# A change to a kernel

A Trainium2 kernel in raw Bass. Each change is traced through the code before it is run; then its result is given, and at the end why.

## The inputs

From the reference program:

~~~python
D_MODEL = 2048
BATCH = 1
SEQ = 256
DEPTH = 1
CHUNK = 64
D_MIX = D_MODEL
NORM_EPS = 1e-6
DSA_WIDTH = D_MIX // 2
DSA_HEAD_DIM = 128
DSA_HEADS = DSA_WIDTH // DSA_HEAD_DIM
IDX_HEADS = 16
IDX_DIM = 64
TOPK_MAX = 256
ROPE_THETA = 10000.0
RWKV_WIDTH = D_MIX - DSA_WIDTH
RWKV_HEAD_DIM = 64
RWKV_HEADS = RWKV_WIDTH // RWKV_HEAD_DIM
DECAY_LORA = 64
AICL_LORA = 64
GATE_LORA = 160
GN_EPS = 64e-5
N_GROUPS = 4
EXPERTS_PER_GROUP = 4
N_EXPERTS = N_GROUPS * EXPERTS_PER_GROUP
TOP_K_IN_GROUP = 2
D_EXPERT = 512
DSA_SPLITS = (DSA_WIDTH, DSA_WIDTH, DSA_WIDTH, IDX_HEADS * IDX_DIM, IDX_DIM, IDX_HEADS)
RWKV_SPLITS = (RWKV_WIDTH, DECAY_LORA, RWKV_WIDTH, RWKV_WIDTH, AICL_LORA, GATE_LORA)
DSA_COLS = sum(DSA_SPLITS)
RWKV_COLS = sum(RWKV_SPLITS)
IN_COLS = DSA_COLS + RWKV_COLS
MIX_WIDTH = D_MODEL // 2
N_BRANCHES = 3
EPS = 1e-6
CHUNK_2 = 128
GM_WIDTH = MIX_WIDTH
GM_GROUP_CH = 128
GM_GROUPS = GM_WIDTH // GM_GROUP_CH
S5_WIDTH = MIX_WIDTH
S5_GROUP_CH = 16
def setup_inputs(seed=0):
    out = dict(first_inputs(seed))
    for name, value in second_inputs(seed + 1).items():
        if name != "x":
            out[name + "_2"] = value
    return out
def setup_inputs(seed=0):
    import zlib
    import numpy as np
    out = dict(_drawn_inputs(seed))
    spreads = {}
    factors = {'q_gain': 6.494,
     'k_gain': 8.0,
     'k_k': 24.227,
     'ln_x_w': 16.124,
     'ln_x_b': 24.054,
     'b_route_group': 8.0,
     'b_route_expert': 29.539,
     'b_gate_2': 7.335,
     'gm_norm_g_2': 43.128,
     's5_lambda_re_2': 64.0,
     's5_lambda_im_2': 50.304,
     's5_log_dt_2': 51.856,
     's5_b_re_2': 64.0,
     's5_b_im_2': 64.0,
     's5_c_re_2': 64.0,
     's5_c_im_2': 64.0,
     's5_b_glu_2': 200.0,
     'g_ffn': 4.439,
     'gm_b_s_2': 19.545,
     's5_w_glu_2': 17.887,
     'norm1_g_2': 4.545,
     's5_d_2': 3.271,
     'norm2_g_2': 8.0}
    for name, (base, spread) in spreads.items():
        noise = np.random.default_rng([zlib.crc32(name.encode()), seed]).standard_normal(out[name].shape)
        drawn = base * np.exp(spread * noise) if base else spread * noise
        out[name] = __import__('jax').numpy.asarray(drawn.astype(out[name].dtype))
    for name, factor in factors.items():
        out[name] = (out[name] * factor).astype(out[name].dtype)
    return out
~~~

## The kernel

This version passes the check below. Parts that the changes do not touch are left out, as marked.

~~~python
from contextlib import ExitStack
import numpy as np
import concourse.bass as bass
from concourse import mybir
F32 = mybir.dt.float32
F32R = mybir.dt.float32r
ALU = mybir.AluOpType
ACT = mybir.ActivationFunctionType
AX_X = mybir.AxisListType.X
P = 128
T = 256
D = 2048
KT = D // P
MIX = D // 2
MT = MIX // P
CH = 64
NCH = T // CH
TT = T // P
IDX_HEADS = 16
# ... lines 20 to 23 left out
UNIT = 2048
RING = 4
WORK = 27600
PIECE = 2 * UNIT
BANKS = 4
S5_TILES = 32
# ... lines 30 to 42 left out
    for before, x in zip(experts, experts[1:]):
        phases += [(*x, "G"), (*before, "D"), (*x, "U")]
    return [(*phase, k) for phase in phases + [(*experts[-1], "D")] for k in range(4)]
def moe_order():
    large, small = moe_phases([(0, j) for j in range(EPG)]), moe_phases(SMALL)
    mean = sum(matmuls(unit[0]) for unit in large + small) / (len(large) + len(small))
    order, done = [], 0
    while small or large:
# ... lines 51 to 55 left out
        order.append((pick or large).pop(0))
# ... lines 57 to 65 left out
def moe_banks():
    taken, turned, place, before = [0] * BANKS, 0, {}, {}
    small = [0]
    def take(key, bank):
        place[key] = bank, taken[bank]
        taken[bank] += 1
# ... lines 72 to 88 left out
            tiles(*x, "T")
# ... lines 90 to 130 left out
for _name, _cols in [("head64", 128), ("perm128", 128), ("perm64", 128), ("up_strict64", CH), ("up_incl64", CH),
                     ("lo_diag16", CH), ("up_diag16", CH), ("lo_in32", CH), ("lo_in64", CH), ("ident64", CH), ("reset", 256),
# ... lines 133 to 138 left out
def constants():
# ... lines 140 to 150 left out
    chunk = lambda a: np.where(i < CH, a, np.roll(a, -CH, axis=1))[:, 0:CH]
# ... lines 152 to 162 left out
    put("reset", (t % CH != 0)[None, :])
# ... lines 164 to 171 left out
HEADS = slice(0, CH), slice(CH, P)
# ... lines 173 to 196 left out
def pairs_in_order(body, ahead):
    order = [(0, name) for names in ahead.values() for name in names]
    for p in range(MT):
        for name in body:
            order.append((p, name))
            if p + 1 < MT:
                order += [(p + 1, n) for n in ahead.get(name, ())]
    return order
PE_BODY = ["tok", "sco", "ksco", "sq2", "sq4", "sq8", "inv16", "t16", "inv32", "t32", "inv64"] \
    + [f"{s}{c}" for c in range(NCH) for s in "WUZ"] + ["gn1", "gn2"]
PE_RW = pairs_in_order(PE_BODY, {"Z0": ("lora", "kks")})
# ... lines 208 to 219 stand in the diff
def filling():
    upto = []
    for p in range(MT):
        steps = [step for step in PE_RW if max(step[0] - (step[1] not in PE_BODY), 0) == p]
        share = np.cumsum([FILL_FIRST[name] if not p and not r and name in FILL_FIRST else FILL.get(name, 2)
                           for r, name in steps])
# ... lines 226 to 229 left out
def build(nc, A, out):
    ctx = ExitStack()
    with ctx:
        def sb(name, shape):
            return ctx.enter_context(nc.sbuf_tensor(name, shape, F32))
        def sem(name):
            return ctx.enter_context(nc.semaphore(name))
        V = sb("V", [P, NV])
        RS = sb("RS", [P, T])
        SS, MS, RT = sb("SS", [P, 4, TT, 4]), sb("MS", [P, 4, TT]), sb("RT", [P, 4, TT])
        ORD = ctx.enter_context(nc.sbuf_tensor("ORD", [P, NG], mybir.dt.int32))
# ... lines 241 to 248 stand in the diff
            shapes += [(f"work{i}", [P, n]) for i, n in enumerate(pieces)]
            spaced = []
            for i, shape in enumerate(shapes):
                spaced += [(f"gap{i}", [P, GAPS[i - 1]])] if 1 <= i <= len(GAPS) and GAPS[i - 1] else []
                spaced.append(shape)
            return spaced
        def split_memory(kind, suffix, pieces):
            with ExitStack() as c:
                all_of_them = [(n, c.enter_context(nc.sbuf_tensor(n + suffix, shape, kind))) for n, shape in places(pieces)]
                return [tensor for n, tensor in all_of_them if not n.startswith("gap")]
        def split_places(kind, suffix, pieces):
            with ExitStack() as c:
                all_of_them = [(n, c.enter_context(nc.sbuf_tensor(n + suffix, shape, kind))) for n, shape in places(pieces)]
                return [tensor for n, tensor in all_of_them if not n.startswith("gap")][6:]
# ... lines 263 to 270 stand in the diff
            return C[:, CON[name][0]:CON[name][1]]
        def vec(name, i=0):
            return V[:, VEC[name][0] + i:VEC[name][0] + i + 1]
        taken = [0]
        def area(n, at=None):
            if at is not None:
                taken[0] = at
            a = work[:, taken[0]:taken[0] + n]
            taken[0] += n
            assert taken[0] <= WORK, taken[0]
            return a
        def cube(a, n):
            return a.rearrange("p (a b) -> p a b", a=n)
        def rounded_floats(at, n):
            assert at % PIECE + n <= PIECE
            return work_r[at // PIECE][:, at % PIECE:at % PIECE + n]
        def rounded(at, n):
            return cube(rounded_floats(at, n * T), n)
# ... lines 289 to 306 left out
        AR_ = Steps(sem("rwkv_act"), ACT_RW)
        DR = Steps(sem("rwkv_dve"), DVE_RW)
# ... lines 309 to 326 left out
        r_sq, r_ms, r_rt, r_turn, h_hi, h_lo = ([sem(f"residual{q}_{n}") for q in range(4)] for n in (
# ... lines 328 to 348 left out
        R_, K_, V_ = (area(T) for _ in range(3))
        EW, EA, G_, CS, CP, KK2, RN, PIN, PINV, PPREV, AM, KM, BON = (area(T) for _ in range(13))
        AR = area(2 * T).rearrange("p (tt a n) -> p tt a n", tt=TT, a=2)
        BT_, KT_ = area(T), area(T)
        TOK = cube(area(3 * T), 3 * NCH)
        VTOK_, BTOK, KTOK = (TOK[:, NCH * _s:NCH * _s + NCH, :] for _s in range(3))
        MBK = area(2 * T).rearrange("p (c a n) -> p c a n", c=NCH, a=2)
        MKK = area(2 * T).rearrange("p (c a n) -> p c a n", c=NCH, a=2)
        MAB, DA, EE, FF, DT, D2, D2T, Q_ = (cube(area(4 * CH), 4) for _ in range(8))
        TM, GM = D2T, DT
        ZB = cube(area((NCH - 1) * CH), NCH - 1)
        ZP, W_ = area(CH), area(CH)
        U_ = cube(area(NCH * CH), NCH)
        Y_, YC = area(T), area(T)
        ENDS = area(NCH)
        ARD, BTOKD, KTOKD = (cube(area((NCH - 1) * P), NCH - 1) for _ in range(3))
        MKD, QD = (cube(area(NCH * P), NCH) for _ in range(2))
        YSQ, G_IN = KK2, DA.rearrange("p n a -> p (n a)")
        ONES = KT_[:, 0:P]
# ... lines 368 to 380 left out
        MX, NMX, SUM, RSUM = (area(16) for _ in range(4))
        assert taken[0] <= 6 * PIECE
# ... lines 383 to 392 left out
        def slots(t, low=0):
            return XG[:, t * PIECE + low * UNIT:t * PIECE + low * UNIT + UNIT]
        def gathered(k, low=0):
            return XG[:, :].rearrange("p (t n) -> p t n", t=TILES)[:, 0:TILES - low, low * UNIT + k * P:low * UNIT + k * P + P]
        H_HI, H_LO = rounded(0, KT), rounded(PIECE, KT)
        tok = [rounded_floats(5 * PIECE + q * UNIT, UNIT) for q in range(2)] + [yt_r[:, q * UNIT:q * UNIT + UNIT] for q in range(2)]
        TOK_HI = [a[:, 0:1024].rearrange("p (tt n) -> p tt n", tt=TT) for a in tok]
        TOK_LO = [a[:, 1024:2048].rearrange("p (tt n) -> p tt n", tt=TT) for a in tok]
# ... lines 401 to 406 left out
        W_HI_MOE_AT = 5 * PIECE
        SEL_AT = 6 * PIECE
        SEL = cube(rounded_floats(SEL_AT, TT * TILES * P), TT)
        BACK = cube(rounded_floats(SEL_AT + TT * TILES * P, TILES * T), TILES)
        ROUTE, ROUTE_HI, ROUTE_LO = C[:, 0:432], C_r[:, 512:944], C_r[:, 1024:1456]
# ... lines 412 to 414 left out
        G1, G2, G3, GH, GO = (cube(area(TT * NG), TT) for _ in range(5))
        E1, E2, E3, O0, O1 = (cube(area(TT * NE), TT) for _ in range(5))
        m1, m2, m3, pg, v0, v1, vs, KEY = (area(TT) for _ in range(8))
        SIZE, RANK, BASE, ORDF, TOP = (area(NG) for _ in range(5))
        HOT0 = area(TT)
        CMP = cube(area(NG * NG), NG)
        KEYS, C5 = cube(area(TT * NG), TT), cube(area(TT * (EPG + 1)), TT)
        CW0, CW = cube(area(TT * EPG), TT), cube(area(TILES * EPG), TILES)
        COMB = cube(area(TILES * (EPG + 1)), TILES)
        S5IN = cube(area(MT * T, 0), MT)
        UV = cube(area(2 * MT * T), 2 * MT)
# ... lines 426 to 438 stand in the diff
        lab, cd, cda, rot, xr, tr = (area(n) for n in (2048, 2048, 2048, 2048, 1024, 1024))
        LAB = lab.rearrange("p (c b n) -> p c b n", c=2, b=MT)
        CD, CDA = by_tile(cd), by_tile(cda)
        ROT = rot.rearrange("p (b c n) -> p b c n", b=2, c=2)
        BBD, BBD2 = by_tile(lab), by_tile(rot)
# ... lines 444 to 447 left out
        POW = xt[:, 0:2048].rearrange("p (f c i n) -> p f c i n", f=2, c=2, i=S5_TILES)
        PT2 = xt[:, 2048:4096].rearrange("p (c n) -> p c n", c=2)
        PB = PT2[:, :, :].rearrange("p c n -> p (c n)").rearrange("p (c n) -> p c n", c=4)
        GVT = xt[:, 0:2048].rearrange("p (tt n) -> p tt n", tt=TT)
        AVT = xt[:, 2048:4096].rearrange("p (tt n) -> p tt n", tt=TT)
        SPAT = cube(area(MT * P, gates_at + 28 * T), MT)
        SPAT_B = area(MT * P)
        ZS, LN_, SP_, WW = (cube(area(2 * 384), 2) for _ in range(4))
# ... lines 456 to 462 stand in the diff
        YA_LO, YA_HI = rounded(MT * T, MT), rounded(2 * MT * T, MT)
        YC_LO, YC_HI = rounded(3 * MT * T, MT), rounded(0, MT)
        YB = YT[:, 0:MT, :]
        SQF = SQ[:, :, :].rearrange("p a t -> p (a t)")
        DIAG = RS[:, :].rearrange("p (tt n) -> p tt n", tt=TT)
        PARTS = [(("g_ffn", H_HI, H_LO)), ("norm1", YT_r, HT_r), ("norm2", H2_HI, H2_LO)]
# ... lines 469 to 495 left out
        def high_half(h):
# ... lines 497 to 500 left out
            return rounded_floats(6 * PIECE, UNIT // 2) if h // 2 >= V_UNIT else sq_r
# ... lines 502 to 504 left out
        def half_high(act, h):
# ... lines 506 to 509 left out
            act.activation(high_half(h), ring[:, u % RING, c], ACT.Copy).then_inc(w_hi, 1)
# ... lines 511 to 525 left out
        def weights(u):
            return (ring[:, slot(u), :] if slot(u) < RING else C[:, 0:UNIT] if slot(u) == RING else
                    work[:, (2 + LAST) * PIECE - UNIT:(2 + LAST) * PIECE])
# ... lines 529 to 531 left out
        def split_high(act, u, more=0, first=False):
# ... lines 533 to 535 left out
            for h in range(2):
                c = slice(h * UNIT // 2, (h + 1) * UNIT // 2)
                act.activation(w_high(u)[:, c], weights(u)[:, c], ACT.Copy).then_inc(w_hi, 1)
# ... lines 539 to 544 left out
        def four_high(act, dst, src, q):
            act.activation(dst[:, 4 * q:4 * q + 4, :], src[:, 4 * q:4 * q + 4, :], ACT.Copy).then_inc(x_hi, 1)
        def four_low(dve, dst, src, high, q, n):
            c = slice(4 * q, 4 * q + 4)
            dve.wait_ge(x_hi, n + 1)
            dve.tensor_tensor(dst[:, c, :], src[:, c, :], high[:, c, :].bitcast(F32), ALU.subtract).then_inc(x_lo, 1)
        def turned(q, k):
            return PX[:, k // 2 % 3, k % 2 * T:k % 2 * T + T]
        def tile_high(act, q, k):
            weight, high, _ = PARTS[q]
            act.wait_ge(r_turn[q], k // 2 + 1)
            act.activation(high[:, k, :], turned(q, k), ACT.Copy, scale=vec(weight, k)).then_inc(h_hi[q], 1)
# ... lines 557 to 566 left out
        def _(sp):
# ... lines 568 to 599 left out
        def _(pe):
# ... lines 601 to 692 left out
            def act(p, name):
                pe.wait_ge(AR_.sem, AR_.at(p, name))
            def dve(p, name):
                pe.wait_ge(DR.sem, DR.at(p, name))
            def done(mm, p, name):
                mm.then_inc(PR.sem, PR.step(p, name))
                fill(PE_AT[p, name])
            def low_rank(p):
                if p:
                    dve(p - 1, "z0")
# ... lines 703 to 706 left out
                done(pe.matmul(PX[:, 2, T:2 * T], GUP[:, 1, cols], LO[:, 2, :], start=False, stop=True), p, "lora")
                act(p, "kk2")
                done(pe.matmul(PX[:, 3, T:2 * T], con("head64"), KK2, start=True, stop=True), p, "kks")
            def pair(p):
                dve(p, "bt")
                if p:
                    dve(p - 1, "var")
                act(p, "lora")
                pe.matmul(PX[:, 3, T:2 * T], con("head64"), AM, start=True, stop=True)
                for n in range(3 * NCH):
                    src, c = (V_, BT_, KT_)[n // NCH], n % NCH
                    for hs in HEADS:
# ... lines 719 to 741 stand in the diff
                            o = PX[rows, bank, n * CH:n * CH + CH]
                            r = right[rows, n, :] if right is not None else con("ident64")[rows, :]
                            mm = pe.matmul(o, left[rows, n, :], r, start=True, stop=True)
# ... lines 745 to 765 stand in the diff
                    done(four(1, left, Q_), p, "t" + t)
                    act(p, "t" + t)
                    dve(p, "g" + t)
                    done(four(3 if t == "16" else 2, TM, GM), p, "inv32" if t == "16" else "inv64")
                def outputs(c):
                    tt, cs = c // 2, slice(64 * (c % 2), 64 * (c % 2) + 64)
                    y = PX[:, 3, c * CH:c * CH + CH]
                    if c:
                        for hs in HEADS:
                            pe.matmul(y[hs, :], ZB[hs, c - 1, :], AR[hs, tt, 1, cs], start=True, stop=False,
                                      skip_group_check=True)
                    for hs in HEADS:
                        pe.matmul(y[hs, :], U_[hs, c, :], MBK[hs, c, 1, :], start=(c == 0), stop=False, skip_group_check=True)
                    for hs in HEADS:
                        mm = pe.matmul(y[hs, :], VTOK_[hs, c, :], MKK[hs, c, 1, :], start=False, stop=True,
                                       skip_group_check=True)
                    return mm
                for c in range(NCH):
                    if c == 1 and p + 1 < MT:
                        act(p + 1, "lora")
                    if c == 0:
                        dve(p, "q64")
                        pe.wait_ge(s_blocks, 3 * p + 3)
                    else:
                        dve(p, f"z{c - 1}")
                        pe.matmul(PX[:, 0, 0:CH], ARD[:, c - 1, :], ZB[:, c - 1, :], start=True, stop=False)
                    done(pe.matmul(PX[:, 0, 0:CH], MKD[:, c, :], VTOK_[:, c, :], start=(c == 0), stop=True), p, f"W{c}")
                    if c + 1 == NCH:
# ... lines 794 to 796 left out
                    done(pe.matmul(PX[:, 1, 0:CH], QD[:, c, :], W_, start=True, stop=True), p, f"U{c}")
                    act(p, f"U{c}")
                    if c + 1 < NCH:
                        pe.matmul(PX[:, 2, 0:CH], BTOKD[:, c, :], U_[:, c, :], start=True, stop=False)
                        done(pe.matmul(PX[:, 2, 0:CH], KTOKD[:, c, :], VTOK_[:, c, :], start=False, stop=True), p, f"Z{c}")
# ... lines 802 to 808 left out
                done(pe.matmul(PX[:, 0, 0:T], con("head64"), Y_, start=True, stop=True), p, "gn1")
                act(p, "ysq")
                done(pe.matmul(PX[:, 1, 0:T], con("head64"), YSQ, start=True, stop=True), p, "gn2")
# ... lines 812 to 1250 left out
            def block_of_hidden(i, first=False):
                u, use = U0["mlp"], B0["mlp"]
                for t in range(KT):
                    split_unit(u + t, use + t, H2_HI, H2_LO, more=i * 32, free=i * 6,
# ... lines 1255 to 1264 left out
        def _(act):
# ... lines 1266 to 1273 left out
            for k in range(KT):
                act.wait_ge(s_x[k // 4], 16)
                act.activation(HT_r[:, k, :], X0[:, k, :], ACT.Copy, scale=vec("g_mix", k)).then_inc(x_tiles, 1)
            half_high(act, 2)
            half_high(act, 3)
            act.dma_start(C[:, :], A["constants"]).then_inc(s_con, 16)
# ... lines 1280 to 1282 left out
            act.dma_start(LORA, A["lora"]).then_inc(s_lora, 16)
# ... lines 1284 to 1301 left out
            def mix(what, dst):
                m, u = MIX_ORDER.index(what), P1_AT[what]
                act.wait_ge(free_bank(u), u // BANKS + 1)
                act.activation(dst, MBF[:, m % 3, 0:T], ACT.Copy, scale=vec("mu", MU_COL[what])).then_inc(s_mixed, 1)
# ... lines 1306 to 1324 left out
            def pe(p, name):
                round_ahead(p, name)
                act.wait_ge(PR.sem, PR.at(p, name))
            def dve(p, name):
                act.wait_ge(DR.sem, DR.at(p, name))
            def done(ins, p, name):
                ins.then_inc(AR_.sem, AR_.step(p, name))
# ... lines 1332 to 1334 left out
            def low_rank(p):
                pe(p, "lora")
                act.activation(EW, PX[:, 0, T:2 * T], ACT.Tanh, scale=0.5, bias=HALVED[:, p:p + 1])
                act.activation(EA, PX[:, 1, T:2 * T], ACT.Tanh, scale=0.5, bias=HALVED[:, 8 + p:9 + p])
                done(act.activation(G_IN, PX[:, 2, T:2 * T], ACT.Copy), p, "lora")
# ... lines 1340 to 1343 left out
                done(act.activation(PPREV, CP, ACT.Exp, scale=-DECAY), p, "exps")
            def key_norms(p):
                act.activation(SS[:, 3, 0, 0:1], con("ones")[:, 0:1], ACT.Ln)
                dve(p, "kmax")
                link(act.activation(RN, RN, ACT.Ln))
# ... lines 1349 to 1372 stand in the diff
                    pe(p, "t" + t)
                    done(four(TM, 0), p, "t" + t)
                if ahead:
                    mix(("k", p + 1), K_)
                for c in range(NCH):
                    pe(p, f"W{c}")
                    done(act.activation(W_, PX[:, 0, 0:CH], ACT.Copy), p, f"W{c}")
                    pe(p, f"U{c}")
                    done(act.activation(U_[:, c, :], PX[:, 1, 0:CH], ACT.Copy), p, f"U{c}")
# ... lines 1382 to 1390 left out
                done(act.activation(Y_, PX[:, 3, 0:T], ACT.Copy), p, "y")
# ... lines 1392 to 1394 left out
                round_ahead(p, "gn2")
# ... lines 1396 to 1409 left out
            def attention():
# ... lines 1411 to 1429 left out
                def take_v(q):
                    u = V_UNIT + q
                    act.wait_ge(unit_done, u + 1)
                    act.activation(DQ[:, DSA_TILES - LATE + q, :], PG[:, u % BANKS, 0:T],
                                   ACT.Copy).then_inc(free_bank(u), 1)
# ... lines 1435 to 1440 left out
                act.activation(RT[:, 3, :], PX[:, 2, T:T + 64].rearrange("p (tt n) -> p tt n", tt=TT)[:, :, 0], ACT.Copy)
                act.activation(WX, PX[:, 2, 0:T].rearrange("p (tt n) -> p tt n", tt=TT)[:, :, 32:32 + IDX_HEADS],
                               ACT.Copy, scale=IDX_HEADS ** -0.5 * 64 ** -0.5).then_inc(a_v, 1)
                for n in range(TT * IDX_HEADS):
                    keys = (n // IDX_HEADS + 1) * P
# ... lines 1446 to 1448 left out
                    act.activation(RL[:, n % 4, 0:keys], PX[:, n % 4, 0:keys], ACT.Relu).then_inc(a_relu, 1)
# ... lines 1450 to 1452 left out
                for g in range(4):
                    act.wait_ge(a_vt, g + 2)
                    c = 4 * (g % 2) * P
                    act.activation(VTOK[:, g // 2, c:c + 4 * P], PX[:, g % 2, :], ACT.Copy,
                                   scale=RT[:, 3, g // 2:g // 2 + 1]).then_inc(a_v, 1)
                for n in range(17):
                    if n < 16:
                        keys = (n // MT + 1) * P
# ... lines 1461 to 1463 left out
                        act.activation(PR_[:, n % 2, 0:keys], LG[:, n % 2, 0:keys], ACT.Exp, bias=NMX[:, n:n + 1],
                                       accum_out=SUM[:, n:n + 1]).then_inc(a_ex, 1)
                    if n >= 1:
                        m = n - 1
                        keys = (m // MT + 1) * P
# ... lines 1469 to 1471 left out
                        act.activation(PT_[:, m % 2, 0:keys], PX[:, 2, 0:keys], ACT.Copy).then_inc(a_pt, 1)
# ... lines 1473 to 1481 left out
            def tokens_high(q):
                for tt in range(TT):
                    act.activation(TOK_HI[q][:, tt, :], residual(tt, q), ACT.Copy).then_inc(t_hi, 1)
            for t in range(KT):
                if t < KT - 2:
                    split_high(act, U0["wo"] + t + 2)
                if t == 1:
                    act.wait_ge(s_route_in, 16)
                    act.activation(ROUTE_HI, ROUTE, ACT.Copy).then_inc(s_route_hi, 1)
# ... lines 1491 to 1503 left out
            act.activation(LGS[0:32, :], PX[0:32, 3, 0:T], ACT.Copy).then_inc(s_lgs, 1)
# ... lines 1505 to 1510 left out
            for k in range(KT):
                act.wait_ge(g_out, k + 1)
                act.activation(gathered(k), expert_bank("gather", k)[:, 0:TILES * P].rearrange("p (t n) -> p t n", t=TILES),
                               ACT.Copy, scale=vec("g_ffn", k)).then_inc(g_hi, 1)
                if k in (5, 11):
                    split_high(act, U0["moe"] + k // 11, first=True)
            def after_unit(n):
                r, j, what, part = MOE_ORDER[n]
                if n == 2:
                    for m in range(2):
                        act.wait_ge(s_back_t, m + 1)
                        act.activation(BACK[:, 2 * m:2 * m + 2 - m, :],
                                       PX[:, m, 0:(2 - m) * T].rearrange("p (a t) -> p a t", t=T),
                                       ACT.Copy).then_inc(s_back_in, 1)
                if r == LAST and what in "GU" and part == 3:
# ... lines 1526 to 1528 left out
                    act.activation(FOLD, expert_bank(r, j, what, 0)[HALF:P, :], ACT.Copy).then_inc(s_small, 1)
# ... lines 1530 to 1546 left out
                if n in TURNED_AT:
                    x = TURNED_AT[n]
                    for i in range(expert_tiles(x[0])):
                        act.wait_ge(s_ht, TURNED_BEFORE[x] + i + 1)
                        if x[0] == LAST:
                            act.activation(HE_BOTH[:, :, 0:HALF], cube(expert_bank(*x, "T", i), 4)[:, :, 0:HALF],
                                           ACT.Copy).then_inc(he_hi, 1)
                            continue
                        act.activation(HE_HI[x[0] > 0][:, i, :], expert_bank(*x, "T", i), ACT.Copy).then_inc(he_hi, 1)
                if what == "D" and r and j == EPG - 1:
                    act.wait_ge(unit_done, U0["moe"] + n + 1)
                    act.activation(slots(r - 1)[:, part * 512:part * 512 + 512], PX[:, part, :], ACT.Copy) \
# ... lines 1559 to 1572 left out
            act.dma_start(S5B, A["s5_b"].rearrange("p (c i n) -> p c i n", c=2, i=S5_TILES)).then_inc(c_par, 16)
            act.dma_start(S5C, A["s5_c"].rearrange("p (c i n) -> p c i n", c=2, i=S5_TILES)).then_inc(c_par, 16)
# ... lines 1575 to 1577 left out
            for n in range(48):
# ... lines 1579 to 1581 left out
                dst = S5IN[:, n, :] if n < 8 else UV[:, n - 8, :] if n < 24 else QKV[:, n - 24, :]
                act.activation(dst, PG[:, use % BANKS, 0:T], ACT.Gelu_apprx_tanh if 8 <= n < 24 else ACT.Copy) \
# ... lines 1584 to 1589 left out
                if n == 8:
                    act.wait_ge(c_par, 32)
                    act.wait_ge(c_zero, 1)
                    for c in range(2):
                        for h in range(2):
                            act.activation(CD[64 * h:64 * h + 64, c, :, 16 * h:16 * h + 16],
                                           S5C[64 * h:64 * h + 64, c, :, :], ACT.Copy,
                                           scale=(1.0, -1.0)[c]).then_inc(c_cd, 1)
                if n in (12, 15):
                    act.wait_ge(c_turn, 1 if n == 12 else 3)
                    for q in range(4):
                        act.activation((LB if n == 12 else LAB)[:, q // 2, 4 * (q % 2):4 * (q % 2) + 4, :],
                                       PX[:, q, :].rearrange("p (m n) -> p m n", m=4), ACT.Copy).then_inc(c_lb, 1)
                if n == 14:
                    act.wait_ge(c_turn, 2)
                    act.activation(CBT, PX[:, 3, 0:T].rearrange("p (b n) -> p b n", b=MT), ACT.Copy).then_inc(c_lb, 1)
# ... lines 1606 to 1609 left out
            def gate_event(g):
# ... lines 1611 to 1618 left out
                elif g in (3, 4):
                    for q in range(4):
                        act.wait_ge(g_t, 4 * (g - 3) + q + 1)
                        dst = (GVT, AVT)[g - 3]
                        act.activation(dst[:, q // 2, 4 * P * (q % 2):4 * P * (q % 2) + 4 * P], PX[:, q, :],
                                       ACT.Copy).then_inc(g_tt, 1)
                for h in range(MT):
                    if g == HEAD_AT[h]:
# ... lines 1627 to 1630 left out
                        link(act.activation(z, PX[:, 0, 0:384], ACT.Copy, scale=P ** -0.5))
# ... lines 1632 to 1687 left out
            def hidden_high(i, t):
                wait_taken(act, B0["mlp"] + t, i * 6)
                act.activation(HID_HI[:, t, :], HID[:, t, :], ACT.Copy).then_inc(hid_hi, 1)
# ... lines 1691 to 1712 left out
            for n in range(4):
# ... lines 1714 to 1716 left out
                act.activation(OUT[:, 0, n * 512:n * 512 + 512], FIN[:, 0, n * 512:n * 512 + 512], ACT.Copy,
                               scale=RT[:, 3, 0:1]).then_inc(s_scaled[0], 1)
        @block.vector
        def _(dve):
# ... lines 1721 to 1784 left out
            def mix(what, dst):
                m, c = MIX_ORDER.index(what), MU_COL[what]
                dve.wait_ge(s_mixed, m + 1)
                return dve.scalar_tensor_tensor(dst, MBF[:, m % 3, 1:T + 1], ONEMU[:, c:c + 1], dst, ALU.mult, ALU.add)
# ... lines 1789 to 1820 left out
            def pe(p, name):
                while halves_used[0] < len(HALF_END) and HALF_END[halves_used[0]] + 1 < PE_AT[p, name]:
                    follow(halves_used[0])
                    halves_used[0] += 1
                dve.wait_ge(PR.sem, PR.at(p, name))
            def act(p, name):
                dve.wait_ge(AR_.sem, AR_.at(p, name))
            def done(ins, p, name):
                ins.then_inc(DR.sem, DR.step(p, name))
# ... lines 1830 to 1833 left out
            def sums(p):
                pe(p, "kks")
                done(dve.tensor_scalar(RN, PX[:, 3, T:2 * T], 1e-24, None, ALU.max), p, "kmax")
                act(p, "lora")
# ... lines 1838 to 1845 left out
            def scaled_keys(p):
# ... lines 1847 to 1850 left out
                dve.tensor_tensor(BT_, EA, PINV, ALU.mult)
                done(dve.tensor_tensor(KT_, KM, PINV, ALU.mult), p, "bt")
            a3 = lambda a: a.rearrange("p (tt n) -> p tt n", tt=TT)
            def scaled_queries(p):
                act(p, "exps")
                dve.scalar_tensor_tensor(AR[:, :, 0, :], a3(RN), -1.0, a3(PPREV), ALU.mult, ALU.mult)
                dve.tensor_copy(ENDS, PIN.rearrange("p (c n) -> p c n", c=NCH)[:, :, CH - 1])
# ... lines 1858 to 1896 stand in the diff
                    pe(p, "t" + t)
                    done(dve.tensor_copy(GM, bank(1)), p, "g" + t)
                    pe(p, "inv" + nxt)
                    if nxt == "32":
                        done(dve.tensor_tensor(Q_, Q_, bank(b), ALU.add), p, "q32")
# ... lines 1902 to 1904 left out
                    for h, hs in enumerate(HEADS):
                        ins = dve.tensor_tensor(QD[hs, :, h * CH:h * CH + CH], Q_[hs], bank(b)[hs], ALU.add)
                    done(ins, p, "q64")
                if ahead:
                    done(mix(("k", p + 1), K_), p + 1, "kmix")
                for c in range(NCH - 1):
# ... lines 1911 to 1916 left out
                    if c:
                        ins = dve.scalar_tensor_tensor(new, PX[:, 2, 0:CH], end, ZP, ALU.mult, ALU.add)
                    else:
                        ins = dve.tensor_scalar(new, PX[:, 2, 0:CH], end, None, ALU.mult)
# ... lines 1921 to 1932 left out
                pe(p, "gn1")
                done(dve.scalar_tensor_tensor(YC, PX[:, 0, 0:T], -1.0 / 64, Y_, ALU.mult, ALU.add), p, "yc")
                pe(p, "gn2")
# ... lines 1936 to 1951 left out
            def attention():
# ... lines 1953 to 1979 left out
                for tt in range(TT):
                    keys = (tt + 1) * P
                    sc = ISC[:, tt, 0:keys]
                    for h in range(IDX_HEADS):
# ... lines 1984 to 1986 left out
                        if h == 0:
                            dve.tensor_scalar(sc, RL[:, n % 4, 0:keys], w, None, ALU.mult).then_inc(a_acc, 1)
                        else:
                            dve.scalar_tensor_tensor(sc, RL[:, n % 4, 0:keys], w, sc, ALU.mult, ALU.add) \
# ... lines 1991 to 1994 left out
                    link(dve.memset(ISC[0:CH, tt, keys - CH:keys], NEG))
# ... lines 1996 to 1998 left out
                    dve.tensor_scalar(BIAS[:, tt, 0:keys], sc, -2.0e38, NEG, ALU.is_gt, ALU.mult).then_inc(a_bias, 1)
                dve.wait_ge(a_bias, 2)
                for n in range(18):
                    if n < 16:
                        tt = n // MT
                        keys = (tt + 1) * P
# ... lines 2005 to 2007 left out
                        link(dve.tensor_tensor_reduce(LG[:, n % 2, 0:keys], PX[:, n % 2, 0:keys], BIAS[:, tt, 0:keys],
                                                      P ** -0.5, -3.0e38, ALU.add, ALU.max, MX[:, n:n + 1]))
                        dve.tensor_scalar(NMX[:, n:n + 1], MX[:, n:n + 1], -1.0, None, ALU.mult).then_inc(a_l, 1)
                    if 1 <= n < 17:
                        m = n - 1
                        keys = (m // MT + 1) * P
                        dve.wait_ge(a_ex, m + 1)
                        link(dve.reciprocal(RSUM[:, m:m + 1], SUM[:, m:m + 1]))
                        dve.tensor_scalar(PR_[:, m % 2, 0:keys], PR_[:, m % 2, 0:keys], RSUM[:, m:m + 1], None,
# ... lines 2017 to 2054 left out
            def router():
# ... lines 2056 to 2060 left out
                b = lambda a, n: a.rearrange("p (t o) -> p t o", o=1).to_broadcast([P, TT, n])
                br = V[:, VEC["b_route"][0]:VEC["b_route"][1]]
                rank = lambda n: con("rank")[:, 0:n].rearrange("p (o n) -> p o n", o=1).to_broadcast([P, TT, n])
# ... lines 2064 to 2077 left out
                for t in range(TT):
                    ins = dve.tensor_tensor(E1[:, t, :].rearrange("p (g e) -> p g e", g=NG),
                                            LGT[:, t, NG:20].rearrange("p (g e) -> p g e", g=NG),
                                            GO[:, t, :].rearrange("p (g o) -> p g o", o=1)
                                            .to_broadcast([P, NG, EPG]), ALU.add)
# ... lines 2083 to 2086 left out
                inner = lambda a: a.rearrange("p (o n) -> p o n", o=1).to_broadcast([P, NG, NG])
                outer = lambda a: a.rearrange("p (n o) -> p n o", o=1).to_broadcast([P, NG, NG])
# ... lines 2089 to 2100 left out
                do(dve.scalar_tensor_tensor(KEYS, BASE.rearrange("p (o n) -> p o n", o=1).to_broadcast([P, TT, NG]),
# ... lines 2102 to 2178 left out
                            dve.tensor_tensor(HE_BOTH[:, :, HALF:P], cube(expert_bank(*x, "T", i), 4)[:, :, 0:HALF],
                                              HE_BOTH[:, :, 0:HALF].bitcast(F32), ALU.subtract) \
                               .then_inc(expert_free(*x, "T", i), 1)
                            continue
                        dve.tensor_tensor(HE_LO[x[0] > 0][:, i, :], expert_bank(*x, "T", i),
                                          HE_HI[x[0] > 0][:, i, :].bitcast(F32), ALU.subtract) \
# ... lines 2185 to 2257 left out
            def s5_input_matrix(kr, ki, matrix):
# ... lines 2259 to 2268 left out
                for h in range(2):
                    hs, cs = slice(64 * h, 64 * h + 64), slice(16 * h, 16 * h + 16)
# ... lines 2271 to 2273 left out
            def s5_output_matrix():
# ... lines 2275 to 2282 left out
                for h in range(2):
                    hs, cs = slice(64 * h, 64 * h + 64), slice(16 * h, 16 * h + 16)
# ... lines 2285 to 2354 left out
            def gate_event(g):
# ... lines 2356 to 2364 left out
                if g == 2:
                    dve.wait_ge(g_in, 32)
                    dve.tensor_scalar(NEGM, con("up_strict"), -NEG, NEG, ALU.mult, ALU.add)
                    dve.tensor_tensor(SPAT, SPAT, con("up_incl").rearrange("p (o n) -> p o n", o=1)
                                      .to_broadcast([P, MT, P]), ALU.mult).then_inc(g_in, 1)
# ... lines 2370 to 2380 left out
                for h in range(MT):
# ... lines 2382 to 2386 left out
                    if g == HEAD_AT[h] + 2:
# ... lines 2388 to 2391 left out
                        dve.tensor_tensor(diag(w), diag(w), two(NEGM), ALU.add).then_inc(b_w, 1)
# ... lines 2393 to 2483 left out
        def _(pool):
# ... lines 2485 to 2487 left out
            for p in range(MT):
                pool.wait_ge(DR.sem, DR.at(p, "ar"))
# ... lines 2490 to 2494 left out
                pool.wait_ge(AR_.sem, AR_.at(p, "tok"))
# ... lines 2496 to 2500 left out
                pool.wait_ge(DR.sem, DR.at(p, "mk"))
# ... lines 2502 to 2519 left out
            ar, ai, sr, si, tmp = PW
# ... lines 2521 to 2579 left out
def lay_out(x):
# ... lines 2581 to 2604 left out
    mr, mdw, mk, mv, mda, mdg = (mu[a:b] for a, b in zip(e2[:-1], e2[1:]))
# ... lines 2606 to 2646 left out
~~~

## The check

Each version is built for the chip and then run in the instruction-level simulator with its race detector on. The run must end, and the outputs must be finite and agree with the reference within bounds. A version can fail by a data race, a semaphore race, a deadlock, NaN or inf, wrong values, a read of memory that it has not written, or a refusal by the build. The simulator fills memory that was never written with NaN and refuses most reads of bytes that still belong to an earlier tile.

## Change 1, to the kernel above

~~~diff
--- before.py
+++ after.py
@@ -208,12 +208,12 @@
 ACT_RW = pairs_in_order(["tok", "g", "mab", "d2", "d4", "d8", "t16", "t32"]
                         + [f"{s}{c}" for c in range(NCH) for s in "WU"] + ["y", "ysq", "grs"],
                         {"U0": ("kk2", "lora"), "U1": ("exps",), "U2": ("rn",)})
-DVE_RW = pairs_in_order(["bon", "mb", "dq", "mk", "d2t", "q1", "q2", "q16", "g16", "q32", "g32", "q64", "z0", "z1", "z2",
+DVE_RW = pairs_in_order(["bon", "mb", "dq", "d2t", "mk", "q1", "q2", "q16", "g16", "q32", "g32", "q64", "z0", "z1", "z2",
                          "yc", "var", "out"],
                         {"q64": ("kmix",), "z0": ("kmax", "cum"), "z1": ("rk",), "z2": ("bt", "ar")})
 PE_AT = {step: n for n, step in enumerate(PE_RW)}
 FILL_UNITS = 6
-FILL = {"tok": 4, "sco": 3, "sq4": 3, "Z2": 4, "gn1": 3, "gn2": 3, "lora": 2, "kks": 2}
+FILL = {"tok": 0, "sco": 7, "ksco": 0, "sq2": 4, "sq4": 3, "Z2": 4, "gn1": 3, "gn2": 3, "lora": 2, "kks": 2}
 FILL.update({f"{s}{c}": 1 for s in "WU" for c in range(NCH)})
 FILL["W3"] = 0
 FILL_FIRST = {"lora": 5, "kks": 14}
@@ -241,8 +241,8 @@
         HALVED = sb("HALVED", [P, 16])
         ONEMU = sb("ONEMU", [P, 27])
         ONEKA = sb("ONEKA", [P, 8])
-        sb("gap", [P, 8])
-        GAPS = (208, 0, 0, 48, 0, 176)
+        sb("gap", [P, 56])
+        GAPS = (208, 0, 0, 48, 0, 128)
         def places(pieces):
             shapes = [("ring", [P, RING, UNIT]), ("HT", [P, KT, T]), ("YT", [P, KT, T]), ("XT", [P, KT, T]),
                       ("C", [P, NC]), ("SQ", [P, 4, T])]
@@ -263,8 +263,6 @@
         ring, HT, YT, XT, C, SQ, work = split_memory(F32, "", [WORK])
         ring_r, HT_r, YT_r, XT_r, C_r, SQ_r, *work_r = split_memory(F32R, "_r", [PIECE] * (WORK // PIECE) + [WORK % PIECE])
         _, XG = split_places(F32R, "_tokens", [2 * PIECE, TILES * PIECE])
-        H2_REST = 208
-        _, H2_LO_, H2_HI_ = split_places(F32R, "_hidden", [4 * PIECE + H2_REST, PIECE, PIECE])
         PG = ctx.enter_context(nc.psum_tensor("PG", [P, BANKS, 512], F32))
         PX = ctx.enter_context(nc.psum_tensor("PX", [P, 4, 512], F32))
         def con(name):
@@ -426,13 +424,13 @@
         QKV = cube(area(3 * MT * T), 3 * MT)
         gates_at = taken[0]
         GT = cube(area(3 * KT * T), 3 * KT)
-        NEGM = area(P)
-        PW = [area(S5_TILES) for _ in range(4)]
+        area(48)
         W_HI2_AT = taken[0]
         area(UNIT)
         (S_DT, S_TH, S_LR, S_N, S_R, S_MAG, S_SIN, S_COS, S_ABR, S_ABI, S_DEN, S_KR, S_KI, S_A, S_B,
          S_LAR, S_MAG2, S_KR2, S_KI2) = (area(S5_TILES) for _ in range(19))
-        PW.append(area(S5_TILES))
+        PW = [area(S5_TILES) for _ in range(5)]
+        NEGM = area(P)
         area(0, gates_at)
         LB = area(2 * MT * P).rearrange("p (c b n) -> p c b n", c=2, b=MT)
         by_tile = lambda a: a.rearrange("p (c i n) -> p c i n", c=2, i=S5_TILES)
@@ -456,7 +454,7 @@
         M_HI = rounded(gates_at, KT)
         HID = cube(area(KT * T, gates_at), KT)
         HID_LO, HID_HI = rounded(gates_at, KT), HT_r
-        H2_LO, H2_HI = (cube(a, KT) for a in (H2_LO_, H2_HI_))
+        H2_HI, H2_LO = rounded(gates_at + 2 * KT * T, KT), rounded(gates_at + KT * T, KT)
         GFIN, FIN = area(D, 0), cube(area(TT * D), TT)
         OUT = yt.rearrange("p (tt n) -> p tt n", tt=TT)
         S5_HI = rounded(4 * MT * T, MT)
@@ -719,23 +717,22 @@
                         mm = pe.matmul(PX[hs, n // 8, n % 8 * CH:n % 8 * CH + CH], src[hs, c * CH:c * CH + CH],
                                        con("ident64")[hs, :], start=True, stop=True)
                 done(mm, p, "tok")
-                act(p, "tok")
-                dve(p, "bon")
-                def scores(keys):
+                def scores(keys, bank):
                     for c in range(NCH):
                         cs = slice(64 * (c % 2), 64 * (c % 2) + 64)
                         for hs in HEADS:
-                            o = PX[hs, 2 + c // 2, P * (c % 2):P * (c % 2) + P].rearrange("p (a n) -> p a n", a=2)
+                            o = PX[hs, bank, P * c:P * c + P].rearrange("p (a n) -> p a n", a=2)
                             mm = pe.matmul(o, keys[hs, c * CH:c * CH + CH], AR[hs, c // 2, :, cs], start=True, stop=True)
                     return mm
+                dve(p, "ar")
                 for c in range(NCH):
                     cs = slice(64 * (c % 2), 64 * (c % 2) + 64)
                     for hs in HEADS:
-                        pe.matmul(PX[hs, c // 2, CH * (c % 2):CH * (c % 2) + CH], AR[hs, c // 2, 0, cs],
+                        pe.matmul(PX[hs, 1, T + CH * c:T + CH * c + CH], AR[hs, c // 2, 0, cs],
                                   BT_[hs, c * CH:c * CH + CH], start=True, stop=True)
-                done(scores(BT_), p, "sco")
-                dve(p, "mb")
-                done(scores(KT_), p, "ksco")
+                done(scores(BT_, 2), p, "sco")
+                act(p, "tok")
+                done(scores(KT_, 0), p, "ksco")
                 def four(bank, left, right):
                     for n in range(NCH):
                         for rows in HEADS:
@@ -745,21 +742,21 @@
                     return mm
                 act(p, "mab")
                 dve(p, "dq")
-                four(0, DT, DA)
-                done(four(1, DA, DT), p, "sq2")
+                dve(p, "bon")
+                four(3, DT, DA)
+                done(four(2, DA, DT), p, "sq2")
                 act(p, "d2")
                 dve(p, "d2t")
-                four(0, D2T, D2)
-                four(1, D2, D2T)
-                dve(p, "mk")
-                done(four(2, D2, Q_), p, "sq4")
+                four(1, D2T, D2)
+                four(2, D2, D2T)
+                done(four(3, D2, Q_), p, "sq4")
                 act(p, "d4")
                 dve(p, "q1")
-                four(0, DT, DA)
-                done(four(3, DA, Q_), p, "sq8")
+                four(1, DT, DA)
+                done(four(2, DA, Q_), p, "sq8")
                 act(p, "d8")
                 dve(p, "q2")
-                done(four(2, D2, Q_), p, "inv16")
+                done(four(3, D2, Q_), p, "inv16")
                 for t, left in (("16", EE), ("32", FF)):
                     dve(p, "q" + t)
                     four(0, Q_, None)
@@ -1349,24 +1346,22 @@
                 done(act.activation(RN, RN, ACT.Exp, scale=-0.5), p, "rn")
             def pair(p):
                 ahead = p + 1 < MT
-                pe(p, "tok")
+                pe(p, "sco")
                 act.activation(TOK[:, 0:8, :], PX[:, 0, :].rearrange("p (n a) -> p n a", n=8), ACT.Copy)
                 done(act.activation(TOK[:, 8:12, :], PX[:, 1, 0:T].rearrange("p (n a) -> p n a", n=4), ACT.Copy), p, "tok")
                 if p:
                     dve(p - 1, "out")
                 done(act.activation(G_, G_IN, ACT.Copy), p, "g")
-                pe(p, "sco")
-                act.activation(MAB[:, 0:2, :], PX[:, 0, 0:P].rearrange("p (n a) -> p n a", n=2), ACT.Copy)
-                done(act.activation(MAB[:, 2:4, :], PX[:, 1, 0:P].rearrange("p (n a) -> p n a", n=2), ACT.Copy), p, "mab")
+                done(act.activation(MAB, PX[:, 1, T:2 * T].rearrange("p (n a) -> p n a", n=4), ACT.Copy), p, "mab")
                 def four(dst, bank):
                     return act.activation(dst, PX[:, bank, 0:T].rearrange("p (n a) -> p n a", n=4), ACT.Copy)
                 pe(p, "sq2")
-                done(four(D2, 0), p, "d2")
+                done(four(D2, 3), p, "d2")
                 pe(p, "sq4")
-                four(DA, 0)
-                done(four(DT, 1), p, "d4")
+                four(DA, 1)
+                done(four(DT, 2), p, "d4")
                 pe(p, "sq8")
-                done(four(D2, 0), p, "d8")
+                done(four(D2, 1), p, "d8")
                 if ahead:
                     mix(("r", p + 1), R_)
                 for t in ("16", "32"):
@@ -1858,39 +1853,33 @@
                 done(dve.tensor_tensor(AR[:, :, 1, :], a3(R_), a3(PIN), ALU.mult), p, "ar")
             def pair(p):
                 ahead = p + 1 < MT
-                pe(p, "tok")
+                pe(p, "sco")
                 done(dve.tensor_tensor(BON, PX[:, 3, T:2 * T], V_, ALU.mult), p, "bon")
-                pe(p, "sco")
                 c0 = CON["up_strict64"][0]
-                m4 = C[:, c0:c0 + 2 * CH].rearrange("p (o n) -> p o n", o=1).to_broadcast([P, TT, 2 * CH])
-                for g in range(2):
-                    ins = dve.tensor_tensor(MBK[:, 2 * g:2 * g + 2, :, :].rearrange("p c a n -> p c (a n)"),
-                                            PX[:, 2 + g, 0:T].rearrange("p (c n) -> p c n", c=2), m4, ALU.mult)
-                done(ins, p, "mb")
+                m4 = C[:, c0:c0 + 2 * CH].rearrange("p (o n) -> p o n", o=1).to_broadcast([P, NCH, 2 * CH])
+                masked = lambda dst, bank: dve.tensor_tensor(dst.rearrange("p c a n -> p c (a n)"),
+                                                             PX[:, bank, :].rearrange("p (c n) -> p c n", c=NCH), m4, ALU.mult)
+                done(masked(MBK, 2), p, "mb")
                 me(p, "mb")
                 bc = lambda name: con(name).rearrange("p (o n) -> p o n", o=1).to_broadcast([P, 4, CH])
                 link(dve.tensor_tensor(DT, MBK[:, :, 0, :], bc("up_diag16"), ALU.mult))
                 act(p, "mab")
                 done(dve.tensor_tensor(DA, MAB, bc("lo_diag16"), ALU.mult), p, "dq")
                 dve.tensor_tensor(Q_, DT, bc("ident64"), ALU.add)
-                pe(p, "ksco")
-                for g in range(2):
-                    ins = dve.tensor_tensor(MKK[:, 2 * g:2 * g + 2, :, :].rearrange("p c a n -> p c (a n)"),
-                                            PX[:, 2 + g, 0:T].rearrange("p (c n) -> p c n", c=2), m4, ALU.mult)
-                done(ins, p, "mk")
                 bank = lambda b: PX[:, b, 0:T].rearrange("p (n a) -> p n a", n=4)
                 pe(p, "sq2")
-                done(dve.tensor_copy(D2T, bank(1)), p, "d2t")
+                done(dve.tensor_copy(D2T, bank(2)), p, "d2t")
+                done(masked(MKK, 0), p, "mk")
                 dve.tensor_tensor(EE, MAB, bc("lo_in32"), ALU.mult)
                 pe(p, "sq4")
-                done(dve.tensor_tensor(Q_, Q_, bank(2), ALU.add), p, "q1")
+                done(dve.tensor_tensor(Q_, Q_, bank(3), ALU.add), p, "q1")
                 dve.tensor_tensor(FF, MAB, bc("lo_in64"), ALU.mult)
                 pe(p, "sq8")
                 me(p, "q1")
-                done(dve.tensor_tensor(Q_, Q_, bank(3), ALU.add), p, "q2")
+                done(dve.tensor_tensor(Q_, Q_, bank(2), ALU.add), p, "q2")
                 pe(p, "inv16")
                 me(p, "q2")
-                done(dve.tensor_tensor(Q_, Q_, bank(2), ALU.add), p, "q16")
+                done(dve.tensor_tensor(Q_, Q_, bank(3), ALU.add), p, "q16")
                 if ahead:
                     mix(("r", p + 1), R_)
                 for t, b, nxt in (("16", 3, "32"), ("32", 2, "64")):
~~~

### Trace

1. Hunks in diff order.
   - DVE_RW moves `mk` after `d2t`. FILL becomes tok 0, sco 7, ksco 0, sq2 4.
   - `gap` goes from 8 to 56 floats and the last GAPS entry from 176 to 128.
   - The `_hidden` split is removed.
   - `area(48)` stands before W_HI2. NEGM and PW move behind the S_ vectors.
   - H2_HI and H2_LO become `rounded(...)` views.
   - PE pair: MAB scores go to bank 1 upper, BT_ scores to bank 2, KT_ scores to bank 0. Waits `ar`, `tok` and `bon` move, `mb` and `mk` go, and the inversion banks are renumbered.
   - ACT pair: the first wait is `sco`, MAB is one copy, and banks are renumbered.
   - DVE pair: the `tok` and `ksco` waits go, the masked products become single instructions, and banks are renumbered.

2. Semaphore order. DVE emits `bon`, `mb`, `dq`, `d2t`, `mk`, `q1`, which is the new DVE_RW order. ACT still emits tok, g, mab, d2, d4, d8. PE still emits tok, sco, ksco, sq2, sq4, sq8, inv16. The Pool wait `DR.at(p, "mk")` takes the new count, which is met only after the MKK product. The counts agree.

3. Fill totals. Old: 4 + 3 + 2 (default) + 2 (default) = 11. New: 0 + 7 + 0 + 4 = 11. The share per pair is unchanged, and FILL_FIRST names only lora and kks.

4. Could the fill of 7 after `sco` hang? `done` increments PR before `fill`, so ACT and DVE pass `pe(p, "sco")`. ACT then needs only `dve(p - 1, "out")` to reach `mab`, and DVE needs `mab` to reach `pe(p, "sq2")`. With sco at index s, sq2 is at s+2. A half ending at s satisfies `HALF_END + 1 < PE_AT` (s+1 < s+2), so DVE follows it before blocking. A half ending at ksco would not qualify, but ksco has fill 0. The bodies of `round_ahead`, `follow` and `fill` are left out; the printed index rule shows no cycle.

5. SBUF base. Growth of 48 floats before `ring` is matched by 48 fewer before `work` (i = 6, GAPS[5]). `work` keeps its address and the total is the same. Both split_memory calls use the same GAPS, so the F32 and F32R views still coincide.

6. Work areas. S5IN 2048 + UV 4096 + QKV 6144 gives gates_at = 12288 = 3·4096, and GT ends at 24576. The tail is area(48) to 24624, W_HI2 to 26672, 19·32 = 608 to 27280, PW 160 to 27440 and NEGM 128 to 27568. WORK is 27600, leaving 32 floats (128 bytes). W_HI2 starts at offset 48 of the last piece (3024 floats) and ends at 2096, so a rounded view fits.

7. H2. H2_LO is at 16384 (piece 4, offset 0, 4096 long) and H2_HI at 20480 (piece 5). The assertion `at % PIECE + n <= PIECE` holds with equality. HID_LO occupies 12288 to 16384, disjoint. The former H2_HI ran to 24784, short of W_HI2 at 24832; the new one ends at 24576, short of 24624. Does H2_LO now hit new live bytes at 16384 to 16592? The old view already covered 16592 upward, including the end of the first 256-float tile there. Most uses of what else lives there are on left-out lines, so no fault can be shown.

8. NEGM and PW against SPAT and heads. SPAT starts at 12288 + 7168 = 19456, SPAT_B ends at 21504, and four 768-float buffers end at 24576. None meets the tail. `ar, ai, sr, si, tmp = PW` still unpacks five. SEL starts at 24576, below the new PW; the moved vectors' other earlier tenants are on left-out lines.

9. PE, tok to sco. Tok fills bank 0, bank 1 columns 0 to 255, and bank 3 upper. Bank 1 upper and bank 2 upper last held lora, and `act(p, "lora")` precedes. Bank 2 lower held Z2 and banks 0/1 held gn1/gn2; `dve(p - 1, "var")` covers these. AR is read after `dve(p, "ar")`, and BT_ and KT_ after `bt`. Could ACT read TOK from bank 1 while PE writes its upper half? ACT now starts with `pe(p, "sco")`, which follows those writes; the Trainium skill says a collision goes by bank and quadrant, so this wait is what matters. The `start=True` writes clear bits, not the tok data.

10. ksco. KT_ scores overwrite bank 0 after `act(p, "tok")`, whose increment sits on the second of two ACT copies. The ACT queue is strict FIFO. Meanwhile ACT reads bank 1 (mab) and DVE reads bank 3 (bon) and bank 2 (mb). These are different banks.

11. sq2. Waits are mab, dq, bon. Bank 3 lower is rewritten after the bon read; its earlier Y contents preceded `var`. Bank 2 is rewritten after `dq`, which follows mb, with `me(p, "mb")` between. DA aliases G_IN: ACT's `g` copy precedes mab, and DVE writes DA only after `act(p, "mab")`.

12. sq4. ACT d2 reads bank 3 and DVE d2t reads bank 2. PE then waits d2 and d2t and writes 1, 2, 3. Bank 1 was released by mab. DVE may still be reading bank 0 for mk, which PE does not touch. Is Q_ ready without the old `mk` wait? `dve.tensor_tensor(Q_, DT, ...)` is issued before D2T's copy. The page warns that same-engine reads need a semaphore, but here PE waits on a later DVE completion, and that queue is strict FIFO. The old `d2t` also came after Q_, so the ordering stays.

13. Is ksco complete when DVE reads bank 0? DVE waits `sq2`, and the Trainium skill on TensorE states that matmuls complete in program order. Yes.

14. sq8 and inv16. ACT d4 reads banks 1 and 2, and DVE q1 reads 3. PE waits both, then writes 1 and 2. ACT d8 reads 1 and DVE q2 reads 2; PE waits both and writes 3, and q16 reads 3. `four(0, Q_, None)` follows `dve(p, "q16")`, later than mk, so bank 0 is free. Reusing DA and DT in d4 is safe: PE's sq2 reads are done, and DVE's DT read precedes d2t.

15. Layout. Scores place chunk c at P·c with (a n) = 128. The mask product reads 4 × 128 = 512 floats against m4 broadcast over NCH = 4, one fp32 bank. MAB reads 4 × 64 from column 256, matching `T + CH * c`. Each DVE product has one PSUM input and an SBUF mask, which is legal.

16. Next pair. MBK and MKK are rewritten after sco/sq2 of p+1, which follow all PE reads of pair p. V_ is read by bon before any later v mix. The final pair has no extra path.

17. Forecast. The riskiest new access is PE rewriting bank 0 with KT_ scores after the delayed tok copies; `act(p, "tok")` before `scores(KT_, 0)` closes it, and `q16` closes the later reuse. Remaining doubt lies in left-out fill code and tenants of the shifted tail. No failure follows from the printed lines, so a pass is expected.

Verdict before the run: it passes the check (chance of passing: 80 in 100).

### Result

The version passed the check. It also gave the right result on a Trainium2 chip.

## Why change 1 passed

A near version failed with a data race:

~~~text
RaceCondition: Single-core race (core 0)
WRITE(work0) without proper synchronization with prior op READ(work0) which is Activation instruction #66, but this WRITE is only synchronized with Activation instructions through #65.
Prior Instruction I-23765 : ACT Activation out=[dt.float32@work0_set+14339:[[27600, 128], [1, 256]]] in=[dt.float32@work0_set+20227:[[27600, 128], [1, 256]], 0, 1, 0] func=ActivationFunctionType.Copy  update:S[rwkv_act]++1
[cut]
~~~

From that version to this one:

~~~diff
--- before.py
+++ after.py
@@ -206,5 +206,5 @@
     + [f"{s}{c}" for c in range(NCH) for s in "WUZ"] + ["gn1", "gn2"]
 PE_RW = pairs_in_order(PE_BODY, {"Z0": ("lora", "kks")})
-ACT_RW = pairs_in_order(["tok", "mab", "g", "d2", "d4", "d8", "t16", "t32"]
+ACT_RW = pairs_in_order(["tok", "g", "mab", "d2", "d4", "d8", "t16", "t32"]
                         + [f"{s}{c}" for c in range(NCH) for s in "WU"] + ["y", "ysq", "grs"],
                         {"U0": ("kk2", "lora"), "U1": ("exps",), "U2": ("rn",)})
@@ -1350,8 +1350,8 @@
                 act.activation(TOK[:, 0:8, :], PX[:, 0, :].rearrange("p (n a) -> p n a", n=8), ACT.Copy)
                 done(act.activation(TOK[:, 8:12, :], PX[:, 1, 0:T].rearrange("p (n a) -> p n a", n=4), ACT.Copy), p, "tok")
-                done(act.activation(MAB, PX[:, 1, T:2 * T].rearrange("p (n a) -> p n a", n=4), ACT.Copy), p, "mab")
                 if p:
                     dve(p - 1, "out")
                 done(act.activation(G_, G_IN, ACT.Copy), p, "g")
+                done(act.activation(MAB, PX[:, 1, T:2 * T].rearrange("p (n a) -> p n a", n=4), ACT.Copy), p, "mab")
                 def four(dst, bank):
                     return act.activation(dst, PX[:, bank, 0:T].rearrange("p (n a) -> p n a", n=4), ACT.Copy)
~~~

`G_IN` is a view of `DA`: `YSQ, G_IN = KK2, DA.rearrange("p n a -> p (n a)")`. In each pair ACT must finish `act.activation(G_, G_IN, ACT.Copy)` before DVE writes the diagonal blocks with `dve.tensor_tensor(DA, MAB, bc("lo_diag16"), ALU.mult)`. The only printed wait between the two in the pair is `act(p, "mab")`. It covers the gate copy because ACT issues `"g"` before `"mab"` and its queue is strict FIFO, as the Trainium skill's PSUM page states. The increment for `mab` therefore comes after the read of `G_IN`.

The near version put the MAB copy first, in both `ACT_RW` and `pair`. The wait for `mab` then stopped one instruction short. The message says so: the read is Activation #66, and the write is synchronized only through #65.

The addresses confirm the pair. From `G_` to `DA` the areas add up to 256 + 10·256 + 512 + 512 + 768 + 512 + 512 + 256 = 5888 floats, and 20227 − 14339 = 5888. The read is thus the `G_` copy. The message does not print the writing instruction; it is likely the `DA` product.

The rule that decides is that a wait on an engine's step covers only the instructions up to that step. It comes from the message and the code.

The trace in hindsight. The forecast was right. Step 11 decided it: it names the alias of `DA` and `G_IN` and closes it with the `g` copy before `mab` and the wait `act(p, "mab")`. Step 17 calls the bank 0 rewrite the riskiest access, and the near run broke at the alias instead; that is a ranking, and its closing lines hold. One slip is in step 1: it lists the `ar` wait among those that move, but the diff adds `dve(p, "ar")` and removes none; before, `dve(p, "bon")` covered it, since `ar` comes before `bon` in `DVE_RW`. 

Step 4 rested on the unprinted `HALF_END`, `fill` and `follow`. Steps 7 and 8 left open the other tenants of the moved SBUF areas, and step 16 relied on the unprinted mix into `V_`. The pass settles these for the simulator's check, and the chip run gave the right result.

To carry over. When copies are reordered on one engine, or a wait names a different step of it, list every alias of the buffers the waiting engine then writes, and check that the last read through each alias comes no later than the awaited step.
